# A change to a kernel

A Trainium2 kernel in raw Bass. Each change is traced through the code before it is run; then its result is given, and at the end why.

## The inputs

From the reference program:

~~~python
D_MODEL = 1024
BATCH = 1
SEQ = 256
DEPTH = 1
D_MIX = 2 * D_MODEL
ATTN_WIDTH = D_MIX // 2
SB_HEAD_DIM = 64
SB_HEADS = ATTN_WIDTH // SB_HEAD_DIM
SB_BLOCK = 128
SSD_WIDTH = D_MIX - ATTN_WIDTH
SSD_HEAD_DIM = 64
SSD_HEADS = SSD_WIDTH // SSD_HEAD_DIM
SSD_GROUPS = 2
SSD_STATE = 128
SSD_CONV_K = 4
SSD_CHUNK = 128
SSD_CONV_CH = SSD_WIDTH + 2 * SSD_GROUPS * SSD_STATE
IN_SPLITS = (ATTN_WIDTH, ATTN_WIDTH, ATTN_WIDTH, SSD_WIDTH, SSD_WIDTH,
             SSD_GROUPS * SSD_STATE, SSD_GROUPS * SSD_STATE, SSD_HEADS)
D_IN = sum(IN_SPLITS)
MEM_LEN = 256
XA_HEADS = 4
XA_HEAD_DIM = D_MODEL // XA_HEADS
D_FF = 2816
EPS = 1e-6
D_CONV = 512
CONV_GROUPS = 8
CONV_WIDTH = 3
HG_HEADS = 4
HG_KD = 128
HG_VD = 128
D_HG = HG_HEADS * HG_KD
D_MIX_2 = D_CONV + D_HG
D_IN_2 = 3 * D_CONV + 4 * D_HG
CHUNK = 32
PEER_HEADS = 8
N_KEYS = 128
N_EXPERTS = N_KEYS * N_KEYS
D_QUERY = 256
HALF_Q = D_QUERY // 2
PEER_TOPK = 16
TOKEN_BLOCK = 128
_drawn_inputs = setup_inputs
def setup_inputs(seed=0):
    out = dict(first_inputs(seed))
    for name, value in second_inputs(seed + 1).items():
        if name != "x":
            out[name + "_2"] = value
    return out
def setup_inputs(seed=0):
    import zlib
    import numpy as np
    out = dict(_drawn_inputs(seed))
    spreads = {}
    factors = {'ffn1_post_g': 3.427,
     'conv_b': 2.771,
     'ssd_norm_g': 3.692,
     'attn_norm_g': 3.743,
     'mix_post_g': 2.876,
     'xa_pre_g': 3.299,
     'xa_post_g': 3.294,
     'ffn2_pre_g': 11.729,
     'ffn2_post_g': 20.773,
     'norm_mix_2': 3.147,
     'conv_gain_2': 45.72,
     'hg_lb_logits_2': 8.0,
     'hg_gain_2': 22.562,
     'norm_ffn_2': 31.027,
     'norm_f_2': 7.709}
    for name, (base, spread) in spreads.items():
        noise = np.random.default_rng([zlib.crc32(name.encode()), seed]).standard_normal(out[name].shape)
        drawn = base * np.exp(spread * noise) if base else spread * noise
        out[name] = __import__('jax').numpy.asarray(drawn.astype(out[name].dtype))
    for name, factor in factors.items():
        out[name] = (out[name] * factor).astype(out[name].dtype)
    return out
~~~

## The kernel

This version passes the check below. Parts that the changes do not touch are left out, as marked.

~~~python
from contextlib import ExitStack
import numpy as np
import concourse.bass as bass
from concourse import mybir
F32 = mybir.dt.float32
F32R = mybir.dt.float32r
U32 = mybir.dt.uint32
BF16 = mybir.dt.bfloat16
F16 = mybir.dt.float16
ACT = mybir.ActivationFunctionType
ALU = mybir.AluOpType
AX_X = mybir.AxisListType.X
P = 128
SEQ = 256
TT = SEQ // P
D = 1024
KT = D // P
D_FF = 2816
FFN_PANELS = D_FF // 256
FFN_KT = D_FF // P
EPS = 1e-6
BLK = 1024
SLOTS = 4
# ... lines 24 to 42 left out
N_COLS = 157
EXPERT_BLOCKS = 128
TURN = 4
STEP0 = 64
FIRST_GATED = STEP0 + 2
STEPS = EXPERT_BLOCKS - STEP0
GROUP = 4
GROUPS = SEQ // GROUP
HG_CHUNK = 32
XN_OK = {k: 2 * sum(j not in (0, 6) for j in range(k)) for k in range(9)}
GATE_SCALE = 2.0 ** 14
TAIL = 4
# ... lines 55 to 57 left out
        self.engine, self.semaphore, self.count = engine, semaphore, 0
        self.dyn, self.scale = None, 1
# ... lines 60 to 64 left out
        self.dyn, self.scale, self.began = dyn, each, self.count
    def leave(self, times):
        assert self.count - self.began == self.scale
        self.count, self.dyn, self.scale = self.began + times * self.scale, None, 1
def at(static, dyn=None, scale=1):
    return static if dyn is None else dyn * scale + static
def build(nc, stream, w_dt, cols, small_row, rows, x, mem, keys, out):
# ... lines 72 to 74 left out
    def sb(name, shape, kb, dt=F32):
        return nc.alloc_sbuf_tensor_at(name, shape, dt, offset=B0 + int(kb * KB))
    def sem(name):
        return ctx.enter_context(nc.semaphore(name))
    PS = ctx.enter_context(nc.psum_tensor("ps", [P, 4096], F32))
    PAIR = [PS[:, 0:1024], PS[:, 1024:2048]]
    ACC = PS[:, 2048:4096].rearrange("p (t n) -> p t n", t=TT)
    XT_PS = PS[:, 0:2048].rearrange("p (k t) -> p k t", k=KT)
    ACC_LO = PS[:, 0:2048].rearrange("p (t n) -> p t n", t=TT)
    RING = sb("ring", [P, SLOTS, BLK], 0)
    WH = sb("w_high", [P, SLOTS, BLK], 16, F32R)
    WL = sb("w_low", [P, SLOTS, BLK], 32, F32R)
# ... lines 87 to 91 left out
    IDENT = sb("ident", [P, P], 64)
    H = sb("h", [P, TT, D], 65)
    XN = sb("xn", [P, TT, D], 73)
    TMP = sb("tmp", [P, TT, D], 81)
    ROWG = sb("row_gain", [P, D], 89)
    COLS = sb("cols", [P, N_COLS], 93)
    STAT = sb("stat", [P, 64], 93.75)
# ... lines 99 to 101 left out
    HTH = sb("hT_high", [P, FFN_KT, SEQ], 113, F32R)
    HTL = sb("hT_low", [P, FFN_KT, SEQ], 135, F32R)
    SG = sb("silu_gate", [P, 2, TT, 256], 157)
    HN = sb("hidden", [P, 2, TT, 256], 161)
    MEM = sb("mem_sb", [P, TT, D], 165)
# ... lines 107 to 111 left out
    BEFORE = sb("before", [P, P], 95.5)
# ... lines 113 to 167 left out
    IOTA = sb("iota", [P, P], 207)
# ... lines 169 to 175 left out
    ROUTE = sb("route", [P, TT, 4, 128], 74.5)
    GSUM = sb("gate_sum", [P, TT, 8], 64.5)
# ... lines 178 to 184 stand in the diff
    IOTA16 = sb("iota_16", [P, P, 2], 73.5, F16)
    GATE_LOW = sb("gate_low", [P, SEQ], 78.5, F16)
    GELU = sb("gelu_out", [P, 2, SEQ], 75.5)
    GE = sb("expert_w", [P, EXPERT_BLOCKS, SEQ], 79)
    WTH = sb("expert_w_high", [P, 4, SEQ], 48, F32R)
    WTL = sb("expert_w_low", [P, 4, SEQ], 52, F32R)
# ... lines 191 to 193 left out
    SUM = sb("last_sum", [P, TT, D], 173)
# ... lines 195 to 216 left out
    def mixer_dst(n, dyn):
        return R[:, n, :] if dyn is None else R[:, bass.ds(dyn + n, 1), :].rearrange("p a n -> p (a n)")
# ... lines 219 to 224 stand in the diff
    def kv_dst(n):
        kv = XAK[:, 4 * n:4 * n + 4, :] if n < 2 else XAV[:, n - 2, :, :]
        return kv.rearrange("p a b -> p (a b)")
    def gate_of(tt):
        return ROUTE[:, tt, 3, :].rearrange("p (h k) -> p h k", h=8)
# ... lines 230 to 237 stand in the diff
    out_done = sem("out_done")
# ... lines 239 to 244 stand in the diff
    ht_high, ht_low = sem("hT_high_done"), sem("hT_low_done")
    prms_ok, acc0_done = sem("post_rms_ok"), sem("result_tile0_done")
# ... lines 247 to 271 left out
    kept, kept_back, last_added = sem("residual_kept"), sem("residual_back"), sem("last_sum_done")
    ks_ps, ks_sb, hot_one, hot_ok, hot_used = (
        sem("key_scores_psum"), sem("key_scores_copied"), sem("hot_one"), sem("hot_ok"), sem("hot_used"))
    gd_ok, gexp_ok, route_ok, rt_ps, rt_ok = (sem("gate_diff"), sem("gate_exp"), sem("route_ok"), sem("routeT_psum"),
                                              sem("routeT_ok"))
    gate16_ok, gate_high_ok, low1_ok = sem("gate_16_ok"), sem("gate_high_ok"), sem("gate_low_at_key1_ok")
    one1_ok, key1_ok, key2_ok, g_ps = sem("one_at_key1_ok"), sem("gate_at_key1_ok"), sem("one_at_key2_ok"), sem("gates_psum")
# ... lines 279 to 284 left out
    yz_ok, z_silu, y_done = sem("yz_ok"), sem("z_silu"), sem("y_done")
    block = ctx.enter_context(nc.Block())
# ... lines 287 to 294 stand in the diff
        for n in range(2, SLOTS):
            sp.dma_start(RING[:, n, :], stream[n]).then_inc(loaded[n], 16)
        sp.dma_start(MEM[:], mem.rearrange("(t p) d -> p t d", p=P)).then_inc(mem_in, 16)
        sp.dma_start(WDT[:], w_dt).then_inc(small_in, 16)
        sp.dma_start(SMALL[:], small_row[0].partition_broadcast(P)).then_inc(small_in, 16)
        def load(n, dyn=None):
            sp.wait_ge(w_split, at(n - SLOTS + 1, dyn))
            src = stream[n] if dyn is None else stream[bass.ds(dyn + n, 1)].rearrange("a p c -> (a p) c")
            sp.dma_start(RING[:, n % SLOTS, :], src).then_inc(loaded[n % SLOTS], 16)
# ... lines 304 to 306 left out
        sp.wait_ge(final_ok, 1)
        sp.dma_start(out[0:P, :], RESULT[:, 0, :]).then_inc(out_done, 16)
        sp.wait_ge(final_ok, 2)
        sp.dma_start(out[P:SEQ, 0:512], RESULT[:, 1, 0:512]).then_inc(out_done, 16)
        sp.wait_ge(right_final, 1)
        sp.dma_start(out[P:SEQ, 512:1024], RESULT[:, 1, 512:1024]).then_inc(out_done, 16)
        sp.wait_ge(out_done, 48)
    @block.gpsimd
    def _(pool):
        pool.memset(IDENT[:], 0.0).then_inc(ident_zero, 1)
# ... lines 317 to 328 left out
        pool.wait_ge(loaded[SLOTS - 1], 16)
        pool.dma_start(ROWG[:], rows[0].partition_broadcast(P)).then_inc(row_in, 16)
        def row_gain(k):
            pool.wait_ge(h_done, 2 * k)
            pool.dma_start(ROWG[:], rows[k].partition_broadcast(P)).then_inc(row_in, 16)
# ... lines 334 to 336 left out
        def ssd():
            pool.wait_ge(dt_d, 3)
            pool.wait_ge(conv_done, 12)
            def adt(tt):
                pool.tensor_tensor(AU[:], SS[:, 12, tt * 16:tt * 16 + 16].unsqueeze(2).to_broadcast([P, 16, P]),
                                   UPTO[:].unsqueeze(1).to_broadcast([P, 16, P]), ALU.mult).then_inc(au_ok, 1)
# ... lines 343 to 390 left out
        pool.wait_ge(gelu_ok, EXPERT_BLOCKS)
        pool.dma_start(LAST_GAIN[:], rows[4].partition_broadcast(P)).then_inc(row_in, 16)
        pool.wait_ge(weighed, GROUPS)
        pool.wait_ge(kept, 16)
        pool.dma_start(H[:], KEPT.rearrange("(t p) d -> p t d", p=P)).then_inc(kept_back, 16)
    @block.scalar
    def _(act):
        chain = Chain(act, act_chain)
        def split(n0, count, dyn=None):
            for n in range(n0, n0 + count):
                act.wait_ge(loaded[n % SLOTS], at(16 * (n // SLOTS + 1), dyn, 16 // SLOTS))
                if dyn is not None or n >= SLOTS:
                    act.wait_ge(w_used, at(n - SLOTS + 1, dyn))
                act.activation(WH[:, n % SLOTS, :], RING[:, n % SLOTS, :], ACT.Copy).then_inc(w_high, 1)
# ... lines 405 to 412 left out
        def pre_square(k, src, tt, groups=1, log=False):
            w, n = D // groups, tt * groups
            for g in range(groups):
                chain(act.activation(XN[:, tt, g * w:g * w + w], src[:, tt, g * w:g * w + w], ACT.Square,
                                     accum_out=STAT[:, n + g:n + g + 1]))
# ... lines 418 to 425 left out
        def updated_square(k, tt, update):
            act.wait_ge(h_done, update + tt + 1)
# ... lines 428 to 436 stand in the diff
            act.activation(dst(n, dyn)[:, 0:512], pair[:, 0:512], ACT.Copy).then_inc(evac_a, 1)
        def ffn_up(stage, f):
            b, e = BASE[stage], f * FFN_PANELS
            def silu(p, parity, dyn=None):
                act.wait_ge(w_used, at(b + PB * (p + 1), dyn, PB))
                if dyn is not None or e + p >= 2:
                    act.wait_ge(hidden_done, at(e + p - 1, dyn))
                for tt in range(TT):
                    last = act.activation(SG[:, parity, tt, :], PAIR[parity][:, tt * 512:tt * 512 + 256], ACT.Silu,
                                          scale=ROW_FACTOR[:, tt:tt + 1])
                last.then_inc(silu_done, 1)
            def high(p, parity, dyn=None):
                act.wait_ge(ht_ps, at(e + p + 1, dyn))
                act.activation(HTH[:, bass.ds(at(2 * p, dyn, 2), 2), :] if dyn is not None
                               else HTH[:, 2 * p:2 * p + 2, :],
                               hidden_psum(p).rearrange("p (k t) -> p k t", k=2),
                               ACT.Copy).then_inc(ht_high, 1)
            split(b + PB, PB)
            act.wait_ge(factor_ok, 2 * f + 2)
            silu(0, 0)
            with act.Fori(0, (FFN_PANELS - 3) // 2) as i:
                for p in (2, 3):
                    split(b + PB * p, PB, i * (2 * PB))
                    silu(p - 1, (p - 1) % 2, i * 2)
                    high(p - 2, p % 2, i * 2)
            p = FFN_PANELS - 1
            split(b + PB * p, PB)
            silu(p - 1, (p - 1) % 2)
            high(p - 2, p % 2)
            split(b + PB * FFN_PANELS, PB)
            silu(p, p % 2)
            high(p - 1, (p - 1) % 2)
            high(p, p % 2)
        def post_square(k, tt, scratch=XN, acc=ACC, eps=STAT[:, EPS_COL:EPS_COL + 1]):
# ... lines 471 to 477 left out
        def plain(stage, panels, dst, after=()):
            b = BASE[stage]
            for n in range(panels):
                split(b + PB * (n + 1), PB)
                evac(stage, dst, n, PAIR[n % 2])
                if n < len(after):
# ... lines 484 to 496 stand in the diff
        pre_square(0, H, 0)
        act.wait_ge(x1_in, 16)
        pre_square(0, H, 1)
        act.wait_ge(small_in, 32)
        act.activation(WDTH[:], WDT[:], ACT.Copy).then_inc(wdt_high, 1)
# ... lines 502 to 655 left out
        for tt in range(TT):
# ... lines 657 to 668 left out
        for bank in range(4):
# ... lines 670 to 759 left out
        def halves(t, half):
            return t[:, 2 * half:2 * half + 2, :]
        b = BASE["w_out_2"] + PB
        for half in range(2):
# ... lines 764 to 766 left out
        for half in range(2):
# ... lines 768 to 772 left out
        for half in range(2):
# ... lines 774 to 787 left out
        act.activation(FACTOR[:], PS[:, 1024:1280], ACT.Copy).then_inc(factor_sb, 1)
        def scaled_highs():
            for half in range(2):
                k4 = slice(4 * half, 4 * half + 4)
                act.wait_ge(xs_scaled, 4 * half + 4)
                act.activation(XTH[:, k4, :], XS[:, k4, :], ACT.Copy).then_inc(xs_high, 1)
        plain("peer_q", 4, mixer_dst, (lambda: None, scaled_highs))
        b, m = BASE["peer_u"], BASE["peer_v"]
        def u_tile(n, dyn=None, slot=None):
# ... lines 797 to 801 left out
        def gate_key1(g, dyn=None):
# ... lines 803 to 809 left out
        for tt in range(TT):
# ... lines 811 to 819 left out
        for tt in range(TT):
# ... lines 821 to 823 left out
        u_tile(STEP0)
        u_tile(STEP0 + 1)
# ... lines 826 to 834 stand in the diff
            gate_key1(s - 1)
        with act.Fori(1, STEPS // 4) as i:
            for q in range(4):
                act.wait_ge(prod_ok, at(q - 3, i * 4))
                u_tile(STEP0 + q, i * 4, GELU[:, q % 2, :])
                gate_key1(q - 1, i * 4)
        def high_half(v, tt):
            t = slice(tt * P, (tt + 1) * P)
            act.activation(WTH[:, v, t], GE[:, v, t], ACT.Copy).then_inc(wt_high, 1)
# ... lines 844 to 849 left out
        def high(v, dyn=None):
            slot = GE[:, v, :] if dyn is None else GE[:, bass.ds(dyn + v, 1), :].rearrange("p a t -> p (a t)")
            act.activation(WTH[:, v % 4, :], slot, ACT.Copy).then_inc(wt_high, 1)
# ... lines 853 to 863 left out
        act.wait_ge(last_added, 1)
        chain(act.activation(MEM[:, 0, :], SUM[:, 0, :], ACT.Square, accum_out=STAT[:, 16:17]))
        act.activation(STAT[:, 18:19], STAT[:, 16:17], ACT.Sqrt, scale=1.0 / D, bias=LAST_EPS[:]).then_inc(prms_ok, 1)
# ... lines 867 to 873 stand in the diff
        act.activation(RESULT[:, 1, 0:512], MEM[:, 1, 0:512], ACT.Copy, scale=STAT[:, 21:22]).then_inc(final_ok, 1)
    @block.vector
    def _(dve):
        chain = Chain(dve, dve_chain)
        def split(n0, count, dyn=None):
            for n in range(n0, n0 + count):
                dve.wait_ge(w_high, at(n + 1, dyn))
                dve.tensor_tensor(WL[:, n % SLOTS, :], RING[:, n % SLOTS, :],
                                  WH[:, n % SLOTS, :].bitcast(F32), ALU.subtract).then_inc(w_split, 1)
# ... lines 883 to 893 left out
        def scaled(k, src, tt, groups=1, log=False):
# ... lines 895 to 903 left out
            dve.wait_ge(rms_ok, 2 * k + tt + 1)
            dve.reciprocal(ROW_FACTOR[:, tt:tt + 1], STAT[:, 4 + tt:5 + tt]).then_inc(factor_ok, 1)
# ... lines 906 to 914 stand in the diff
            dve.wait_ge(w_used, at(BASE[stage] + PB * (n + 1), dyn, PB))
            dve.tensor_copy(dst(n, dyn)[:, 512:1024], pair[:, 512:1024]).then_inc(evac_d, 1)
        def ffn_up(stage, f):
            b, e = BASE[stage], f * FFN_PANELS
            def hidden(p, parity, dyn=None):
                dve.wait_ge(silu_done, at(e + p + 1, dyn))
                if dyn is not None or e + p >= 2:
                    dve.wait_ge(ht_ps, at(e + p - 1, dyn))
                for tt in range(TT):
                    last = dve.scalar_tensor_tensor(HN[:, parity, tt, :], PAIR[parity][:, tt * 512 + 256:tt * 512 + 512],
                                                    ROW_FACTOR[:, tt:tt + 1], SG[:, parity, tt, :], ALU.mult, ALU.mult)
                last.then_inc(hidden_done, 1)
            def low(p, parity, dyn=None):
                dve.wait_ge(ht_high, at(e + p + 1, dyn))
                w = bass.ds(at(2 * p, dyn, 2), 2) if dyn is not None else slice(2 * p, 2 * p + 2)
                dve.tensor_tensor(HTL[:, w, :], hidden_psum(p).rearrange("p (k t) -> p k t", k=2),
                                  HTH[:, w, :].bitcast(F32), ALU.subtract).then_inc(ht_low, 1)
            split(b + PB, PB)
            dve.wait_ge(factor_ok, 2 * f + 2)
            hidden(0, 0)
            with dve.Fori(0, (FFN_PANELS - 3) // 2) as i:
                for p in (2, 3):
                    split(b + PB * p, PB, i * (2 * PB))
                    hidden(p - 1, (p - 1) % 2, i * 2)
                    low(p - 2, p % 2, i * 2)
            p = FFN_PANELS - 1
            split(b + PB * p, PB)
            hidden(p - 1, (p - 1) % 2)
            low(p - 2, p % 2)
            split(b + PB * FFN_PANELS, PB)
            hidden(p, p % 2)
            low(p - 1, (p - 1) % 2)
            low(p, p % 2)
# ... lines 948 to 950 left out
        def post_add(k, tt, factor, acc=ACC):
# ... lines 952 to 955 left out
            dve.scalar_tensor_tensor(H[:, tt, :], TMP[:, tt, :], factor, H[:, tt, :],
                                     ALU.mult, ALU.add).then_inc(h_done, 1)
# ... lines 958 to 960 left out
        def plain(stage, panels, dst, after=()):
            b = BASE[stage]
            for n in range(panels):
                split(b + PB * (n + 1), PB)
                evac(stage, dst, n, PAIR[n % 2])
                if n < len(after):
                    after[n]()
        def kv_evac(n):
            evac(f"kv{n}", lambda *_: kv_dst(n), 0, KV_PAIR[n])
# ... lines 970 to 978 stand in the diff
        dve.wait_ge(small_in, 32)
        dve.wait_ge(wdt_high, 1)
        dve.tensor_tensor(WDTL[:], WDT[:], WDTH[:].bitcast(F32), ALU.subtract).then_inc(wdt_ok, 1)
        ffn_up("ffn1_up", 0)
# ... lines 983 to 1194 left out
        for tt in range(TT):
# ... lines 1196 to 1199 left out
        for tt in range(TT):
# ... lines 1201 to 1211 left out
        for bank in range(4):
# ... lines 1213 to 1309 left out
        for tt in range(TT):
# ... lines 1311 to 1338 left out
        def halves(t, half):
# ... lines 1340 to 1343 left out
        for half in range(2):
            dve.tensor_tensor(halves(Y, half), halves(Y, half), halves(BG, half), ALU.mult).then_inc(c2_d, 1)
        split(b, 1)
        for half in range(2):
# ... lines 1348 to 1352 left out
        for half in range(2):
# ... lines 1354 to 1357 left out
        def add_product(tt, w=slice(0, D)):
# ... lines 1359 to 1420 left out
        for tt in range(TT):
# ... lines 1422 to 1434 left out
            dve.tensor_tensor(gate_of(tt), CTOP[:, tt, :, :], CTOP[:, tt, :, 0:1].to_broadcast([P, 8, 16]),
                              ALU.subtract).then_inc(gd_ok, 1)
            if tt:
                dve.wait_ge(hot_used, 2 * tt)
            for p in range(2):
                dve.tensor_tensor(HOT[:, p, :, :], CDIGF[:, tt, p, :].unsqueeze(2).to_broadcast([P, 128, 16]),
                                  IOTA[:, 0:16].unsqueeze(1).to_broadcast([P, 128, 16]),
                                  ALU.is_equal).then_inc(hot_one, 1)
# ... lines 1443 to 1457 left out
        for tt in range(TT):
            dve.tensor_tensor(gate_of(tt), gate_of(tt),
                              GSUM[:, tt, :].unsqueeze(2).to_broadcast([P, 8, 16]), ALU.mult).then_inc(gate16_ok, 1)
        for tt in range(TT):
            dve.wait_ge(gate16_ok, tt + 1)
            dve.tensor_copy(GATE16[:, tt, :], ROUTE[:, tt, 3, :]).then_inc(gate16_ok, 1)
        for tt in range(TT):
            dve.wait_ge(gate16_ok, tt + 3)
            dve.tensor_copy(ROUTE[:, tt, 2, :], GATE16[:, tt, :]).then_inc(gate_high_ok, 1)
        for tt in range(TT):
            dve.wait_ge(gate_high_ok, tt + 1)
            dve.tensor_tensor(ROUTE[:, tt, 3, :], ROUTE[:, tt, 3, :], ROUTE[:, tt, 2, :],
                              ALU.subtract).then_inc(route_ok, 1)
        def pairs(row, g, dyn):
            t = bass.ds(at(GROUP * g, dyn, GROUP), GROUP)
            return row[:, t].rearrange("p (a b) -> p a b", b=2).unsqueeze(2).to_broadcast([P, GROUP // 2, P, 2])
        def hot1(g, dyn=None):
            if dyn is not None or g >= 1:
                dve.wait_ge(key1_ok, at(g, dyn))
                dve.wait_ge(low1_ok, at(g, dyn))
            dve.tensor_tensor(OAE[:], IOTA16[:].unsqueeze(1).to_broadcast([P, GROUP // 2, P, 2]),
                              pairs(KEY_T[:, 0, :], g, dyn), ALU.is_equal).then_inc(one1_ok, 1)
# ... lines 1480 to 1489 stand in the diff
                dve.wait_ge(g_ps, at(g - 1, dyn))
            dve.tensor_tensor(OAL[:, g % 2, :, :, :], OAE[:], pairs(GATE_LOW, g, dyn), ALU.mult).then_inc(low1_ok, 1)
        def weigh(g, dyn=None, blocks=None):
            dve.wait_ge(g_ps, at(g + 1, dyn))
            if blocks:
                dve.wait_ge(prod_ok, at(g + blocks, dyn))
            w = GE[:, :, bass.ds(at(GROUP * g, dyn, GROUP), GROUP)]
            o = 1024 + g % 2 * 512
            dve.scalar_tensor_tensor(w, PS[:, o:o + 512].rearrange("p (t n) -> p n t", n=P), 1.0 / GATE_SCALE, w,
                                     ALU.mult, ALU.mult).then_inc(weighed, 1)
        def block_weighed(s, dyn=None, late=True):
            dve.wait_ge(gelu_ok, at(STEP0 + s + 1, dyn))
# ... lines 1502 to 1507 left out
        dve.wait_ge(rt_ok, 2)
# ... lines 1509 to 1520 left out
        weigh(0)
        hot2(2)
        hot1(2)
        with dve.Fori(1, STEPS // 4) as i:
# ... lines 1525 to 1534 stand in the diff
        hot2(STEPS - 1)
        def low_half(v, tt):
            t = slice(tt * P, (tt + 1) * P)
            dve.wait_ge(wt_high, 4 * tt + v + 1)
            dve.tensor_tensor(WTL[:, v, t], GE[:, v, t], WTH[:, v, t].bitcast(F32), ALU.subtract).then_inc(wt_low, 1)
        low_half(0, 0)
        low_half(1, 0)
        dve.memset(LAST_EPS[:], EPS).then_inc(eps_ok, 1)
# ... lines 1543 to 1550 left out
        def low(v, dyn=None):
            dve.wait_ge(wt_high, at(v + 5, dyn))
            slot = GE[:, v, :] if dyn is None else GE[:, bass.ds(dyn + v, 1), :].rearrange("p a t -> p (a t)")
            dve.tensor_tensor(WTL[:, v % 4, :], slot, WTH[:, v % 4, :].bitcast(F32), ALU.subtract).then_inc(wt_low, 1)
# ... lines 1555 to 1563 left out
        dve.tensor_tensor(SUM[:, 0, :], ACC[:, 0, :], H[:, 0, :], ALU.add).then_inc(last_added, 1)
        post_inverse(4, 0)
        dve.scalar_tensor_tensor(RESULT[:, 0, :], SUM[:, 0, :], STAT[:, 20:21], LAST_GAIN[:], ALU.mult, ALU.mult
                                 ).then_inc(final_ok, 1)
# ... lines 1568 to 1577 stand in the diff
        dve.scalar_tensor_tensor(RESULT[:, 1, 512:1024], SUM[:, 1, 512:1024], STAT[:, 21:22], LAST_GAIN[:, 512:1024],
                                 ALU.mult, ALU.mult).then_inc(right_final, 1)
    @block.tensor
    def _(pe):
        def product(out, high, low, w_hi, w_lo, start, stop):
            pe.matmul(out, high, w_hi, start=start, stop=False, skip_group_check=True)
            pe.matmul(out, low, w_hi, start=False, stop=False, skip_group_check=True)
            return pe.matmul(out, high, w_lo, start=False, stop=stop, skip_group_check=True)
        def turn_tile(k, tt, kts=range(KT)):
            if k == 0:
                pe.wait_ge(ident_ok, 1)
                pe.wait_ge(x1_in if tt else x_in, 16)
            elif k == 6:
                pe.wait_ge(h_done, 5 + tt)
            elif k == 8 and tt and 0 in kts:
                pe.wait_ge(left_added, 1)
            elif k == 8:
                pe.wait_ge(h_done, 9 + tt)
            else:
                pe.wait_ge(xn_ok, XN_OK[k] + tt + 1)
            rows = H if k in (0, 6, 8) else XN
# ... lines 1599 to 1607 stand in the diff
        def panel_tokens(n0, pair, dyn=None, blocks=range(PB), high=XTH, low=XTL):
            for b in blocks:
                s = (n0 + b) % SLOTS
                pe.wait_ge(w_split, at(n0 + b + 1, dyn))
# ... lines 1612 to 1618 left out
        def panel_features(n0, pair, dyn=None, blocks=range(PB), high=XTH, low=XTL, norm=None):
            for b in blocks:
                s = (n0 + b) % SLOTS
                pe.wait_ge(w_split, at(n0 + b + 1, dyn))
# ... lines 1623 to 1629 left out
        def plain(stage, kinds, norm):
            for n, kind in enumerate(kinds):
                if n >= 2:
                    pe.wait_ge(evac_a, EVAC[stage] + n - 1)
                    pe.wait_ge(evac_d, EVAC[stage] + n - 1)
                if n:
                    (panel_tokens if kind == "t" else panel_features)(BASE[stage] + PB * n, PAIR[n % 2])
                else:
                    panel_features(BASE[stage], PAIR[0], norm=norm)
        def panel_by_tile(b, norm, turn_after):
            for tt in range(TT):
# ... lines 1641 to 1650 stand in the diff
                    if tt:
                        last.then_inc(w_used, 1)
                    elif n == turn_after:
                        turn_tile(norm, 1)
        def ffn_up(stage, f, norm, turn_after):
            b, e = BASE[stage], f * FFN_PANELS
            def up(p, parity, dyn=None):
                if dyn is not None or e + p >= 2:
                    pe.wait_ge(hidden_done, at(e + p - 1, dyn))
                panel_tokens(b + PB * p, PAIR[parity], None if dyn is None else dyn * PB)
            def turn(p, parity, dyn=None):
                pe.wait_ge(hidden_done, at(e + p + 1, dyn))
                if dyn is not None or e + p >= 2:
                    pe.wait_ge(ht_low, at(e + p - 1, dyn))
                for ft in range(2):
                    for tt in range(TT):
                        o = ft * SEQ + tt * P
                        last = pe.transpose(hidden_psum(p)[:, o:o + P], HN[:, parity, tt, ft * P:(ft + 1) * P], IDENT[:])
                last.then_inc(ht_ps, 1)
            if e:
                pe.wait_ge(hidden_done, e - 1)
            panel_by_tile(b, norm, turn_after)
            up(1, 1)
            turn(0, 0)
            with pe.Fori(0, (FFN_PANELS - 3) // 2) as i:
                for p in (2, 3):
                    up(p, p % 2, i * 2)
                    turn(p - 1, (p - 1) % 2, i * 2)
            p = FFN_PANELS - 1
            up(p, p % 2)
            turn(p - 1, (p - 1) % 2)
            pe.wait_ge(ht_low, e + FFN_PANELS - 2)
            down = stage.replace("up", "down")
            rows_product(down, FFN_KT, range(2))
            turn(p, p % 2)
            rows_product(down, FFN_KT, range(2, 6))
            pe.wait_ge(ht_low, e + FFN_PANELS)
        def row_block(stage, kt, tt, high, low, acc, kts):
            n, t = BASE[stage] + kt, slice(tt * P, (tt + 1) * P)
            for half in range(2):
                w = slice(half * 512, half * 512 + 512)
                last = product(acc[:, tt, w], high[:, kt % high.shape[1], t], low[:, kt % high.shape[1], t],
                               WH[:, n % SLOTS, w], WL[:, n % SLOTS, w], kt == 0, kt == kts - 1)
            return last
        def rows_product(stage, kts, part, high=HTH, low=HTL, acc=ACC, norm=None):
            for kt in part:
                pe.wait_ge(w_split, BASE[stage] + kt + 1)
# ... lines 1698 to 1704 stand in the diff
                    pe.wait_ge(halves, 5 + (kt - kts + TAIL) // 2)
# ... lines 1706 to 1711 stand in the diff
            (panel_features if n < 2 else panel_tokens)(BASE[f"kv{n}"], KV_PAIR[n], None, blocks, MTH, MTL)
# ... lines 1713 to 1720 stand in the diff
        turn_tile(1, 1)
        rows_product("ffn1_down", FFN_KT, range(11, FFN_KT - TAIL))
        rows_tail("ffn1_down", FFN_KT)
# ... lines 1724 to 1810 left out
        for kt in range(KT):
# ... lines 1812 to 1817 left out
        for tt in range(TT):
# ... lines 1819 to 1831 left out
        for tt in range(TT):
# ... lines 1833 to 1913 left out
        for tt in range(TT):
# ... lines 1915 to 1920 left out
        for half in range(2):
# ... lines 1922 to 1939 left out
                last.then_inc(xo_ps, 1)
        for kt in range(4):
# ... lines 1942 to 1949 stand in the diff
        turn_tile(7, 0)
        def late(n, blocks=range(PB)):
# ... lines 1952 to 1972 left out
        def chunk_kv(tt):
            for j in range(4 - tt):
                rows = slice(HG_CHUNK * j, HG_CHUNK * (j + 1))
# ... lines 1976 to 1980 left out
        def head_products(tt):
# ... lines 1982 to 1986 left out
            for n in range(max(1, 4 * tt), 4 * tt + 4):
                rows = slice(HG_CHUNK * (n % 4), HG_CHUNK * (n % 4 + 1))
# ... lines 1989 to 2026 left out
        for half in range(2):
# ... lines 2028 to 2032 left out
        for kt in range(4, 8):
# ... lines 2034 to 2037 left out
        for half in range(2):
# ... lines 2039 to 2072 left out
        def u_block(n, dyn=None):
# ... lines 2074 to 2076 left out
            pe.wait_ge(w_split, at(b + n + 1, dyn))
# ... lines 2078 to 2087 left out
        for tt in range(TT):
# ... lines 2089 to 2096 left out
        with pe.Fori(1, STEP0 // 4) as i:
            for n in range(4):
                u_block(n, i * 4)
        u_block(STEP0)
        u_block(STEP0 + 1)
# ... lines 2102 to 2111 stand in the diff
            pe.wait_ge(key2_ok, at(g + 1, dyn))
            pe.wait_ge(low1_ok, at(g + 1, dyn))
            if dyn is not None or g >= 2:
# ... lines 2115 to 2133 stand in the diff
            for half in range(2):
                w = slice(half * 512, half * 512 + 512)
                last = product(ACC[:, tt, w], WTH[:, v % 4, t], WTL[:, v % 4, t], WH[:, v % SLOTS, w], WL[:, v % SLOTS, w],
# ... lines 2137 to 2139 left out
        for v in range(4):
            pe.wait_ge(w_split, m + v + 1)
# ... lines 2142 to 2148 left out
        def v_block(v, dyn=None):
            pe.wait_ge(w_split, at(m + v + 1, dyn))
# ... lines 2151 to 2153 left out
        with pe.Fori(1, EXPERT_BLOCKS // 4 - 1) as i:
            for v in range(4):
                v_block(v, i * 4)
        for v in range(EXPERT_BLOCKS - TAIL, EXPERT_BLOCKS):
            pe.wait_ge(w_split, m + v + 1)
# ... lines 2159 to 2166 stand in the diff
            last.then_inc(done, 1)
    ctx.close()
def panels(w):
    n = w.shape[1] // 512
    return w.reshape(PB, 2, P, n, 512).transpose(3, 0, 2, 1, 4).reshape(n * PB, P, BLK)
# ... lines 2172 to 2177 left out
def kernel(**inputs):
# ... lines 2179 to 2195 left out
    cols = np.concatenate(
# ... lines 2197 to 2217 left out
~~~

## The check

Each version is built for the chip and then run in the instruction-level simulator with its race detector on. The run must end, and the outputs must be finite and agree with the reference within bounds. A version can fail by a data race, a semaphore race, a deadlock, NaN or inf, wrong values, a read of memory that it has not written, or a refusal by the build. The simulator fills memory that was never written with NaN and refuses most reads of bytes that still belong to an earlier tile.

## Change 1, to the kernel above

~~~diff
--- before.py
+++ after.py
@@ -178,7 +178,7 @@
     GATE16 = sb("gate_high_16", [P, TT, 128], 65, F16)
     OAH = sb("gate_high_at_key1", [P, 2, GROUP, P], 64.5, F16)
     OAL = sb("gate_low_at_key1", [P, 2, GROUP // 2, P, 2], 66.5, F16)
-    OB = sb("one_at_key2", [P, 2, GROUP, P], 68.5, F16)
+    OB = sb("one_at_key2", [P, 2, GROUP // 2, P, 2], 68.5, F16)
     OAE = sb("one_at_key1", [P, GROUP // 2, P, 2], 70.5, F16)
     GATE_HIGH = sb("gate_high", [P, SEQ], 71.5)
     KEY_T = sb("keysT", [P, 2, SEQ], 72.5, F16)
@@ -219,6 +219,13 @@
     def xt_psum(k, tt):
         o = 0 if k == 3 else (0 if k in (1, 5) else 2048) + tt * 1024
         return PS[:, o:o + 1024].rearrange("p (k t) -> p k t", k=KT)
+    def by_pairs(k, tt):
+        return k in (0, 6) and tt == 0
+    def xt_tile(k, tt, kt):
+        if by_pairs(k, tt):
+            o = 1024 + kt // 2 * 512 + kt % 2 * P
+            return PS[:, o:o + P]
+        return xt_psum(k, tt)[:, kt, :]
     def hidden_psum(p):
         o = 1024 + (p - 9) * 512 if p >= FFN_PANELS - 2 else 2048 + p % 2 * 512
         return PS[:, o:o + 512]
@@ -230,8 +237,10 @@
     def by_head(t, k):
         return t[:, k % 2, :].rearrange("p (h n) -> p h n", h=2)
     loaded = [sem(f"loaded{i}") for i in range(SLOTS)]
+    first_in, first_high, first_low = sem("first_half_loaded"), sem("first_half_high"), sem("first_half_split")
     w_high, w_split, w_used = sem("w_high_done"), sem("w_split_done"), sem("w_used")
     const_in, x_in, x1_in, mem_in, row_in = sem("const_in"), sem("x_in"), sem("x1_in"), sem("mem_in"), sem("row_in")
+    middle_done, middle_ok = sem("last_middle_done"), sem("last_middle_ok")
     x_right_in, left_done, right_done, left_square, left_ok, left_gained = (
         sem("x_right_in"), sem("last_left_done"), sem("last_right_done"), sem("last_left_square"), sem("last_left_ok"),
         sem("last_left_gained"))
@@ -239,6 +248,7 @@
     ident_zero, ident_ok = sem("ident_zero"), sem("ident_ok")
     act_chain, dve_chain = sem("act_chain"), sem("dve_chain")
     eps_ok, rms_ok, xn_ok, factor_ok = sem("eps_ok"), sem("rms_ok"), sem("xn_ok"), sem("row_factor_ok")
+    xt_pair = sem("xT_psum_first_pairs")
     xt_ps, xt_high, xt_low = sem("xT_psum"), sem("xT_high_done"), sem("xT_low_done")
     evac_a, evac_d = sem("evac_act"), sem("evac_dve")
     silu_done, hidden_done, ht_ps = sem("silu_done"), sem("hidden_done"), sem("hT_psum")
@@ -287,8 +297,8 @@
     @block.sync
     def _(sp):
         sp.dma_start(H[:, 0, 0:512], x[0:P, 0:512]).then_inc(x_in, 16)
-        sp.dma_start(COLS[:], cols).then_inc(const_in, 16)
-        sp.dma_start(RING[:, 0, :], stream[0]).then_inc(loaded[0], 16)
+        sp.dma_start(RING[:, 0, 0:512], stream[0][:, 0:512]).then_inc(first_in, 16)
+        sp.dma_start(RING[:, 0, 512:1024], stream[0][:, 512:1024]).then_inc(loaded[0], 16)
         sp.dma_start(H[:, 0, 512:1024], x[0:P, 512:1024]).then_inc(x_right_in, 16)
         sp.dma_start(RING[:, 1, :], stream[1]).then_inc(loaded[1], 16)
         sp.dma_start(H[:, 1, :], x[P:SEQ, :]).then_inc(x1_in, 16)
@@ -428,9 +438,12 @@
             pre_square(k, H, tt)
         def highs(k, gain, tt, high=XTH, kts=range(KT)):
             for kt in kts:
-                if kt % 4 == 0:
+                if by_pairs(k, tt) and kt < 4:
+                    if kt % 2 == 0:
+                        act.wait_ge(xt_pair, k // 3 + kt // 2 + 1)
+                elif kt % 4 == 0:
                     act.wait_ge(xt_ps, 4 * k + 2 * tt + kt // 4 + 1)
-                act.activation(high[:, kt, tt * P:(tt + 1) * P], xt_psum(k, tt)[:, kt, :], ACT.Copy,
+                act.activation(high[:, kt, tt * P:(tt + 1) * P], xt_tile(k, tt, kt), ACT.Copy,
                                scale=COLS[:, GAIN_COL[gain] + kt:GAIN_COL[gain] + kt + 1]).then_inc(xt_high, 1)
         def evac(stage, dst, n, pair, dyn=None):
             act.wait_ge(w_used, at(BASE[stage] + PB * (n + 1), dyn, PB))
@@ -484,13 +497,18 @@
                     after[n]()
         def kv_evac(n):
             evac(f"kv{n}", lambda *_: kv_dst(n), 0, KV_PAIR[n])
+        act.dma_start(COLS[:], cols).then_inc(const_in, 16)
         act.preload_act_table_set("sqrt_and_others")
         act.wait_ge(eps_ok, 1)
         act.wait_ge(const_in, 16)
         highs(0, "ffn1", 0, kts=range(0, 4))
-        split(0, 1)
+        act.wait_ge(first_in, 16)
+        act.activation(WH[:, 0, 0:512], RING[:, 0, 0:512], ACT.Copy).then_inc(first_high, 1)
+        act.wait_ge(loaded[0], 16)
+        act.activation(WH[:, 0, 512:1024], RING[:, 0, 512:1024], ACT.Copy).then_inc(w_high, 1)
+        split(1, 1)
         highs(0, "ffn1", 0, kts=range(4, 8))
-        split(1, 3)
+        split(2, 2)
         highs(0, "ffn1", 1)
         act.wait_ge(x_in, 16)
         act.wait_ge(x_right_in, 16)
@@ -826,9 +844,10 @@
         for tt in range(TT):
             act.wait_ge(rt_ps, tt + 1)
             t = slice(tt * P, (tt + 1) * P)
-            act.activation(KEY_T[:, :, t], PS[:, 1024:1280].rearrange("p (a n) -> p a n", a=2), ACT.Copy)
-            act.activation(GATE_HIGH[:, t], PS[:, 1280:1408], ACT.Copy)
-            act.activation(GATE_LOW[:, t], PS[:, 1408:1536], ACT.Copy).then_inc(rt_ok, 1)
+            o = 1024 + tt * 512
+            act.activation(KEY_T[:, :, t], PS[:, o:o + 256].rearrange("p (a n) -> p a n", a=2), ACT.Copy)
+            act.activation(GATE_HIGH[:, t], PS[:, o + 256:o + 384], ACT.Copy)
+            act.activation(GATE_LOW[:, t], PS[:, o + 384:o + 512], ACT.Copy).then_inc(rt_ok, 1)
         gate_key1(0)
         for s in (2, 3):
             u_tile(STEP0 + s, slot=GELU[:, s % 2, :])
@@ -867,7 +886,9 @@
         act.wait_ge(last_added, 2)
         act.activation(MEM[:, 1, 0:512], SUM[:, 1, 0:512], ACT.Square, accum_out=STAT[:, 22:23]).then_inc(left_square, 1)
         act.wait_ge(last_added, 3)
-        chain(act.activation(MEM[:, 1, 512:1024], SUM[:, 1, 512:1024], ACT.Square, accum_out=STAT[:, 17:18]))
+        act.activation(MEM[:, 1, 512:768], SUM[:, 1, 512:768], ACT.Square, accum_out=STAT[:, 24:25]).then_inc(left_square, 1)
+        act.wait_ge(last_added, 4)
+        chain(act.activation(MEM[:, 1, 768:1024], SUM[:, 1, 768:1024], ACT.Square, accum_out=STAT[:, 17:18]))
         act.wait_ge(left_ok, 1)
         act.activation(STAT[:, 19:20], STAT[:, 17:18], ACT.Sqrt, scale=1.0 / D, bias=STAT[:, 23:24]).then_inc(prms_ok, 1)
         act.wait_ge(left_gained, 2)
@@ -906,9 +927,12 @@
         def lows(k, gain, tt, high=XTH, low=XTL, kts=range(KT)):
             t = slice(tt * P, (tt + 1) * P)
             for kt in kts:
-                if kt % 4 == 0:
+                if by_pairs(k, tt):
+                    if kt % 2 == 0:
+                        dve.wait_ge(xt_high, 16 * k + 8 * tt + kt + 2)
+                elif kt % 4 == 0:
                     dve.wait_ge(xt_high, 16 * k + 8 * tt + kt + 4)
-                dve.scalar_tensor_tensor(low[:, kt, t], xt_psum(k, tt)[:, kt, :],
+                dve.scalar_tensor_tensor(low[:, kt, t], xt_tile(k, tt, kt),
                                          COLS[:, GAIN_COL[gain] + kt:GAIN_COL[gain] + kt + 1],
                                          high[:, kt, t].bitcast(F32), ALU.mult, ALU.subtract).then_inc(xt_low, 1)
         def evac(stage, dst, n, pair, dyn=None):
@@ -970,9 +994,13 @@
         dve.memset(STAT[:, EPS_COL:EPS_COL + 1], EPS).then_inc(eps_ok, 1)
         dve.wait_ge(const_in, 16)
         lows(0, "ffn1", 0, kts=range(0, 4))
-        split(0, 1)
+        for half, high, low in ((0, first_high, first_low), (1, w_high, w_split)):
+            w = slice(half * 512, half * 512 + 512)
+            dve.wait_ge(high, 1)
+            dve.tensor_tensor(WL[:, 0, w], RING[:, 0, w], WH[:, 0, w].bitcast(F32), ALU.subtract).then_inc(low, 1)
+        split(1, 1)
         lows(0, "ffn1", 0, kts=range(4, 8))
-        split(1, 3)
+        split(2, 2)
         lows(0, "ffn1", 1)
         row_factor(0, 0)
         row_factor(0, 1)
@@ -1480,10 +1508,8 @@
         def hot2(g, dyn=None):
             if dyn is not None or g >= 2:
                 dve.wait_ge(g_ps, at(g - 1, dyn))
-            t = bass.ds(at(GROUP * g, dyn, GROUP), GROUP)
-            dve.tensor_tensor(OB[:, g % 2, :, :], IOTA[:].unsqueeze(1).to_broadcast([P, GROUP, P]),
-                              KEY_T[:, 1, t].unsqueeze(2).to_broadcast([P, GROUP, P]),
-                              ALU.is_equal).then_inc(key2_ok, 1)
+            dve.tensor_tensor(OB[:, g % 2, :, :, :], IOTA16[:].unsqueeze(1).to_broadcast([P, GROUP // 2, P, 2]),
+                              pairs(KEY_T[:, 1, :], g, dyn), ALU.is_equal).then_inc(key2_ok, 1)
         def low1(g, dyn=None):
             dve.wait_ge(one1_ok, at(g + 1, dyn))
             if dyn is not None or g >= 2:
@@ -1525,10 +1551,16 @@
             for q in range(4):
                 block_weighed(q - 1, i * 4)
                 low1(q - 2, i * 4)
-                weigh(q - 3, i * 4, 1)
-                hot2(q - 1, i * 4)
-                split(b + STEP0 + 3 + q, 1, i * 4)
-                hot1(q - 1, i * 4)
+                if q % 2:
+                    split(b + STEP0 + 3 + q, 1, i * 4)
+                    hot1(q - 1, i * 4)
+                    weigh(q - 3, i * 4, 1)
+                    hot2(q - 1, i * 4)
+                else:
+                    weigh(q - 3, i * 4, 1)
+                    hot2(q - 1, i * 4)
+                    split(b + STEP0 + 3 + q, 1, i * 4)
+                    hot1(q - 1, i * 4)
         block_weighed(STEPS - 1)
         low1(STEPS - 2)
         split(m + 3, 1)
@@ -1568,10 +1600,16 @@
         dve.wait_ge(left_done, 1)
         dve.tensor_tensor(SUM[:, 1, 0:512], ACC[:, 1, 0:512], H[:, 1, 0:512], ALU.add).then_inc(last_added, 1)
         dve.wait_ge(left_square, 1)
-        dve.tensor_scalar(STAT[:, 23:24], STAT[:, 22:23], 1.0 / D, EPS, ALU.mult, ALU.add).then_inc(left_ok, 1)
+        dve.tensor_scalar(STAT[:, 23:24], STAT[:, 22:23], 1.0 / D, EPS, ALU.mult, ALU.add).then_inc(middle_ok, 1)
         dve.tensor_tensor(MEM[:, 1, 0:512], SUM[:, 1, 0:512], LAST_GAIN[:, 0:512], ALU.mult).then_inc(left_gained, 1)
+        dve.wait_ge(middle_done, 1)
+        dve.tensor_tensor(SUM[:, 1, 512:768], ACC[:, 1, 512:768], H[:, 1, 512:768], ALU.add).then_inc(last_added, 1)
+        dve.wait_ge(left_square, 2)
+        dve.wait_ge(middle_ok, 1)
+        dve.scalar_tensor_tensor(STAT[:, 23:24], STAT[:, 24:25], 1.0 / D, STAT[:, 23:24], ALU.mult, ALU.add
+                                 ).then_inc(left_ok, 1)
         dve.wait_ge(right_done, 1)
-        dve.tensor_tensor(SUM[:, 1, 512:1024], ACC[:, 1, 512:1024], H[:, 1, 512:1024], ALU.add).then_inc(last_added, 1)
+        dve.tensor_tensor(SUM[:, 1, 768:1024], ACC[:, 1, 768:1024], H[:, 1, 768:1024], ALU.add).then_inc(last_added, 1)
         dve.wait_ge(prms_ok, 10)
         dve.reciprocal(STAT[:, 21:22], STAT[:, 19:20]).then_inc(left_gained, 1)
         dve.wait_ge(left_gained, 2)
@@ -1599,9 +1637,11 @@
             for kt in kts:
                 if k == 0 and tt == 0 and kt == 4:
                     pe.wait_ge(x_right_in, 16)
-                last = pe.transpose(xt_psum(k, tt)[:, kt, :], rows[:, tt, kt * P:(kt + 1) * P], IDENT[:])
-                if kt % 4 == 3:
-                    last.then_inc(xt_ps, 1)
+                last = pe.transpose(xt_tile(k, tt, kt), rows[:, tt, kt * P:(kt + 1) * P], IDENT[:])
+                if by_pairs(k, tt) and kt in (1, 3):
+                    last.then_inc(xt_pair, 1)
+                elif kt % 4 == 3:
+                    last.then_inc(xt_ps, 2 if by_pairs(k, tt) else 1)
         def turned(k, tt, kts):
             if k is not None:
                 pe.wait_ge(xt_low, 16 * k + 8 * tt + kts)
@@ -1641,10 +1681,14 @@
                 t = slice(tt * P, (tt + 1) * P)
                 for n in range(PB):
                     s = (b + n) % SLOTS
-                    if tt == 0:
+                    if tt == 0 and b + n:
                         pe.wait_ge(w_split, b + n + 1)
                     turned(norm, tt, 2 * n + 2)
                     for kt in (2 * n, 2 * n + 1):
+                        if tt == 0 and b + n == 0:
+                            pe.wait_ge((first_low, w_split)[kt], 1)
+                            if kt:
+                                turn_tile(0, 0, range(4, 8))
                         w = slice((kt % 2) * 512, (kt % 2) * 512 + 512)
                         last = product(PAIR[0][:, tt * 512:(tt + 1) * 512], XTH[:, kt, t], XTL[:, kt, t],
                                        WH[:, s, w], WL[:, s, w], kt == 0, kt == KT - 1)
@@ -1698,7 +1742,7 @@
                 turned(norm, 1, kt % KT + 1)
                 row_block(stage, kt, 0, high, low, acc, kts)
                 row_block(stage, kt, 1, high, low, acc, kts).then_inc(w_used, 1)
-        def rows_tail(stage, kts, high=HTH, low=HTL, acc=ACC, halves=None):
+        def rows_tail(stage, kts, high=HTH, low=HTL, acc=ACC, halves=None, turn=None):
             for kt in range(kts - TAIL, kts):
                 pe.wait_ge(w_split, BASE[stage] + kt + 1)
                 if halves:
@@ -1706,6 +1750,8 @@
                 last = row_block(stage, kt, 0, high, low, acc, kts)
             last.then_inc(acc0_done, 1)
             for kt in range(kts - TAIL, kts):
+                if turn is not None and kt == kts - 1:
+                    turn_tile(turn, 0)
                 row_block(stage, kt, 1, high, low, acc, kts).then_inc(w_used, 1)
         pe.wait_ge(ident_ok, 1)
         def kv_panel(n, blocks=range(PB)):
@@ -1713,8 +1759,8 @@
         def kv_out(n):
             pe.wait_ge(evac_a, EVAC[f"kv{n}"] + 1)
             pe.wait_ge(evac_d, EVAC[f"kv{n}"] + 1)
-        turn_tile(0, 0)
-        ffn_up("ffn1_up", 0, 0, 0)
+        turn_tile(0, 0, range(0, 4))
+        ffn_up("ffn1_up", 0, 0, 1)
         rows_product("ffn1_down", FFN_KT, range(6, 9))
         turn_tile(1, 0)
         rows_product("ffn1_down", FFN_KT, range(9, 11))
@@ -1942,8 +1988,7 @@
             pe.wait_ge(xo_low, kt // 2 + 1)
             rows_product("xa_o", 8, range(kt, kt + 1))
         pe.wait_ge(xo_low, 4)
-        rows_tail("xa_o", 8)
-        turn_tile(6, 0)
+        rows_tail("xa_o", 8, turn=6)
         ffn_up("ffn2_up", 1, 6, 2)
         rows_product("ffn2_down", FFN_KT, range(6, FFN_KT - TAIL))
         rows_tail("ffn2_down", FFN_KT)
@@ -2102,10 +2147,9 @@
         for tt in range(TT):
             pe.wait_ge(route_ok, tt + 1)
             pe.wait_ge(hot_used, 2 * tt + 2)
-            if tt:
-                pe.wait_ge(rt_ok, tt)
             for a in range(4):
-                last = pe.transpose(PS[:, 1024 + a * P:1152 + a * P], ROUTE[:, tt, a, :], IDENT[:])
+                o = 1024 + tt * 512 + a * P
+                last = pe.transpose(PS[:, o:o + P], ROUTE[:, tt, a, :], IDENT[:])
             last.then_inc(rt_ps, 1)
         def gates(g, dyn=None):
             pe.wait_ge(key1_ok, at(g + 1, dyn))
@@ -2115,19 +2159,21 @@
                 pe.wait_ge(weighed, at(g - 1, dyn))
             for j in range(GROUP):
                 o = 1024 + g % 2 * 512 + j * P
-                pe.matmul(PS[:, o:o + P], OB[:, g % 2, j, :], OAH[:, g % 2, j, :], start=True, stop=False)
-                last = pe.matmul(PS[:, o:o + P], OB[:, g % 2, j, :], OAL[:, g % 2, j // 2, :, j % 2],
+                pe.matmul(PS[:, o:o + P], OB[:, g % 2, j // 2, :, j % 2], OAH[:, g % 2, j, :], start=True, stop=False)
+                last = pe.matmul(PS[:, o:o + P], OB[:, g % 2, j // 2, :, j % 2], OAL[:, g % 2, j // 2, :, j % 2],
                                  start=False, stop=True)
             last.then_inc(g_ps, 1)
         for s in (2, 3):
             u_block(STEP0 + s)
-            if s == 2:
-                pe.wait_ge(rt_ok, 2)
-            gates(s - 2)
+        pe.wait_ge(rt_ok, 2)
+        gates(0)
+        gates(1)
         with pe.Fori(1, STEPS // 4) as i:
             for q in range(4):
                 u_block(STEP0 + q, i * 4)
-                gates(q - 2, i * 4)
+                if q % 2:
+                    gates(q - 3, i * 4)
+                    gates(q - 2, i * 4)
         gates(STEPS - 2)
         def v_half(v, tt, end=False, first=False):
             t = slice(tt * P, (tt + 1) * P)
@@ -2159,8 +2205,7 @@
             pe.wait_ge(wt_low, v + 5)
             last = v_half(v, 0, v == EXPERT_BLOCKS - 1)
         last.then_inc(acc0_done, 1)
-        for half, done in enumerate((left_done, right_done)):
-            w = slice(half * 512, half * 512 + 512)
+        for w, done in ((slice(0, 512), left_done), (slice(512, 768), middle_done), (slice(768, 1024), right_done)):
             for v in range(EXPERT_BLOCKS - TAIL, EXPERT_BLOCKS):
                 last = product(ACC[:, 1, w], WTH[:, v % 4, P:SEQ], WTL[:, v % 4, P:SEQ], WH[:, v % SLOTS, w],
                                WL[:, v % SLOTS, w], False, v == EXPERT_BLOCKS - 1)
~~~

### Trace

1. Hunks in order.
- `OB` becomes [P, 2, 2, P, 2] F16, still 2048 B per partition.
- `xt_tile`: for k in (0, 6), tt 0, the transposes go to PS column 1024 + kt//2·512 + kt%2·128.
- New semaphores `first_in/high/low`, `middle_done/ok`, `xt_pair`.
- SP loads ring slot 0 in two halves; the `COLS` DMA moves to ACT.
- ACT `highs` waits on `xt_pair`; block 0 is split in halves.
- ACT route copies read column 1024 + tt·512.
- The last ACT square is cut into 512:768 (`STAT[:, 24]`) and 768:1024.
- DVE `lows` waits per pair; block 0 in halves; `hot2` uses `IOTA16` and `pairs`.
- The DVE loop is reordered on odd q; the last add is cut in three.
- PE `turn_tile` increments change; `panel_by_tile` gets half waits; `rows_tail(turn=6)`.
- Route transposes use two banks and lose their `rt_ok` wait.
- `gates` is issued two at a time; the last product is cut in three column ranges.

2. Banks of `xt_tile`, at 512 fp32 columns a bank. kt 0,1 go to bank 2, kt 2,3 to bank 3, kt 4,5 to bank 4, kt 6,7 to bank 5. Tile 1 stays at 3072, banks 6 and 7. `PAIR[0]` is banks 0 and 1.
Can two engines meet in one bank? ACT reads bank 2 after `xt_pair` ≥ 1, set on kt 1, while PE writes bank 3. DVE waits `xt_high` ≥ 16k + kt + 2, so both ACT reads of that bank are finished before it reads. ACT reads banks 4 and 5 after `xt_ps` ≥ 4k + 2, set on kt 7. `up(1, 1)` rewrites banks 2 and 3 only after `turned(norm, 1, 8)`. No shared bank here.

3. Counts. `xt_pair` gains 2 at k=0 and 2 at k=6. The waits `k // 3 + kt // 2 + 1` are 1, 2 and 3, 4, which match. `xt_ps` gains 2 on kt 7, the same total per tile as before, so later thresholds hold. An increment of 2 on `xt_ps` is new; the builder's handling of it is not printed and is not weighed.

4. Start-up order. PE: `turn_tile(0, 0, range(0, 4))`, `turned` 2, `first_low`, product kt 0, `w_split` ≥ 1, transposes 4..7, product kt 1. ACT gives `first_high` and `w_high` 1 before its wait on `xt_ps` 2. DVE gives `first_low` and `w_split` 1 after `lows` 0..3, which need only `xt_pair`. So PE reaches kt 7 with no cycle.
Block n=2 needs `w_split` 3, from `split(2, 2)` after `highs` 4..7, which is reachable. `x_right_in` still guards kt 4. The transposes land in banks 4 and 5, so the open group in bank 0 keeps its written-bits. Both halves of `RING[:, 0]` are read behind their own DMA semaphore. `COLS` is read by ACT and DVE after `const_in` ≥ 16.

5. `turn=6`. `turn_tile(6, 0)` now runs before the last block of tile 1 and writes banks 2 to 5. Banks 4 and 5 are `ACC[:, 0]`. The wait `pe.wait_ge(h_done, 5 + tt)` is met by `post_add` of tile 0, which ends that tile's use of them. `ACC[:, 1]`, banks 6 and 7, is untouched. The ACT and DVE order around `xa_o` and the last readers of banks 2 and 3 are left out.

6. Route transposes. tt 0 fills bank 2 and tt 1 fills bank 3. The removed wait `rt_ok` ≥ tt guarded reuse of bank 2, which no longer happens. ACT reads bank 2 while PE writes bank 3. `pe.wait_ge(rt_ok, 2)` still precedes `gates(0)`. The earlier readers of bank 3 are left out.

7. `OB`. `pairs` maps token 2a+b to index [a, :, b], and `gates` reads `OB[:, g % 2, j // 2, :, j % 2]`, which is token j. `OAL` has the same indexing. The Trainium skill (TensorE: Matmul & The Clock Gate) lists strided weight columns as an allowed read pattern. The rewrite of the slot is guarded by `g_ps` ≥ g − 1.

8. The gates loop, i=1. PE issues u68, u69, gates 2, gates 3, u70, u71, gates 4, gates 5.
DVE q=0 needs `g_ps` 2, given before the loop, and yields `low1(2)`, `weigh(1)`, `hot2(3)`, `hot1(3)`.
DVE q=1 gives `low1(3)` and `hot1(4)` before `weigh(2)` waits on `g_ps` 3. gates 2 needs `key2_ok` 3, `low1_ok` 3 and `weighed` 1; gates 3 needs 4, 4 and 2. All are produced ahead of that wait.
gates 5 needs `low1(5)` at q=3, behind `gelu_ok` 71, which follows u70, already issued. A middle trip repeats this with an offset of 4. i=15 ends on gates 61, and `gates(STEPS - 2)` follows as before. No cycle shows in the printed waits; the prologue and `u_block` waits are left out.

9. Last statistics. `STAT[:, 23]` = s22/D + EPS, then + s24/D, behind `middle_ok` and `left_square` 2. The Sqrt adds s17/D after `left_ok`. The sum covers all 1024 columns. `last_added` reaches 3 at the middle add and 4 at the right add, matching ACT. The products keep `start=False`, so no bits are cleared.

10. Last product, banks. `ACC = PS[:, 2048:4096]`, so `ACC[:, 1, w]` starts at column 3072. Range 0:512 is 3072..3583, bank 6. Range 512:768 is 3584..3839 and range 768:1024 is 3840..4095. Both are bank 7, on all 128 partitions.
PE increments `middle_done` on the last middle matmul, then issues 4 × 3 matmuls into `ACC[:, 1, 768:1024]`. The printed loop has no wait between the ranges.
DVE runs `dve.wait_ge(middle_done, 1)` and then `tensor_tensor(SUM[:, 1, 512:768], ACC[:, 1, 512:768], H[:, 1, 512:768], ALU.add)`. Does anything order this read against those twelve writes? `right_done` is waited on only afterwards, and PE never waits on `last_added`. The read and the writes are unordered.
The Trainium skill (PSUM — Partial Sum Buffer) states that a TensorE write and a VectorE read in one bank and quadrant collide even at disjoint columns, and that guards go by bank. The old cut at 512 put the two ranges in banks 6 and 7; the new cut at 768 falls inside bank 7.

11. Weighing. Steps 2 to 9 close on printed lines, or stop where lines are left out, with no fault shown. Step 10 gives a PE write and a DVE read of bank 7 that lack ordering on every schedule, near the end of the run. No printed fault comes earlier. The forecast is a data race, reported as a PSUM bank conflict on the middle add.

Verdict before the run: it fails with a data race (chance of passing: 10 in 100).

### Result

The version failed with a data race.

~~~text
PsumBankConflict: PSUM bank conflict (core 0): DVE READ(ps) and the earlier PE WRITE(ps) both use PSUM bank 7, partitions 0-31, and nothing orders them: the earlier instruction is PE instruction #10058 and engine DVE is only synchronized with PE instructions through #10046.
Prior Instruction I-10134 :  PE Matmult out=[dt.float32@ps_set+3840:[[4096, 128], [1, 256]]] in=[dt.float32r@w_low_51_set+3840:[[4096, 128], [1, 256]], dt.float32r@expert_w_high_137_set+896:[[1024, 128], [1, 128]]] start_tensor_calc=False stop_tensor_calc=True tile_size=(128, 128) tile_position=(0, 0)  update:S[last_right_done]++1
Current Instruction I-4473 : DVE TensorTensor wait:S[last_middle_done]>=1 out=[dt.float32@last_sum_142_set+1536:[[2048, 128], [1, 256]]] in=[dt.float32@ps_set+3584:[[4096, 128], [1, 256]], dt.float32@h_55_set+1536:[[2048, 128], [1, 256]]] op=AluOpType.add  update:S[last_sum_done]++1
~~~

## Trying a fix

Step 10 found it: DVE I-4473 reads `ps+3584` after `last_middle_done`; PE I-10134 writes `ps+3840`, both in bank 7. PE instruction #10058 stands twelve past #10046. PE must wait for the middle add, `last_added` 3; delaying that add to `right_done` would undo the cut.

~~~diff
--- before.py
+++ after.py
@@ -2207,4 +2207,6 @@
         last.then_inc(acc0_done, 1)
         for w, done in ((slice(0, 512), left_done), (slice(512, 768), middle_done), (slice(768, 1024), right_done)):
+            if done is right_done:
+                pe.wait_ge(last_added, 3)
             for v in range(EXPERT_BLOCKS - TAIL, EXPERT_BLOCKS):
                 last = product(ACC[:, 1, w], WTH[:, v % 4, P:SEQ], WTL[:, v % 4, P:SEQ], WH[:, v % SLOTS, w],
~~~

The third `last_added` increment sits on the middle add, so its bank 7 read ends before the right matmuls start. The add needs `middle_done` and `left_square` 1, both obtainable first, so no cycle forms. The fourth increment follows `right_done`, hence follows the wait. The remaining risk is a later fault the conflict hid, such as another use of `STAT[:, 24:25]` or values; most of the run had already passed. Chance of passing: 90 in 100.

The patched version passed the check.

The pass confirms the cause and the count of 3, and no hidden fault showed; the patched version was not run on a chip. The patch cures the fault: PE starts the right range only after DVE's read. It gives up the overlap of the middle add with the right matmuls, and PE now also waits for what DVE issues before that add, `left_square` 1 included. The three-way cut and the later square of 512:768 stay.

## Why change 1 failed

The deciding rule comes from the Trainium skill (PSUM — Partial Sum Buffer): two engines in one bank and quadrant collide even at disjoint columns, and colliding reads mostly return wrong data. A chip would be harmed whenever the two overlap (not run). Before the change the cut at 512 fell on the boundary of banks 6 and 7, so the early read and the later matmuls used different banks.

The trace in hindsight. Step 10 decided it, and it holds. Steps 5, 6 and 8 stopped at left-out lines, and the counts taken from the loop prologue in step 8 rested on them. Step 3 left the increment of 2 on `xt_ps` unweighed. The patch touches none of those lines and the patched version passed, so those doubts are settled for the build and the simulator; the chip is not run. The trace named no second fault.

To carry over. When a matmul output in PSUM is cut into finer column ranges so that another engine can read one range early, compute the bank of each range (512 fp32 columns a bank). If the range being read shares a bank and a 32-partition quadrant with matmuls still to come, a semaphore on that range alone does not order the read against them.
